# Transformer layer with stick-breaking attention, pooled mixing, gated feed-forward and embedding gate

A Trainium2 kernel in Tile, and a series of changes to it. Each change is traced through the code, then its result is given.

The kernel projects 32 sample and 2048 prompt tokens in three pairs of column blocks (`WS`): `prep` transposes each input block and splits it into high and low F32R parts, and `mm3` forms each product with three matmuls. Keys, queries, values and pooled features go to the DRAM scratch tensors `KS`, `QS`, `VS` and `HX`. Attention runs per query group and head through `part_a` (scores, sigmoids, running product), `part_b` (transposes) and `part_c` (value matmuls), and its normalised result goes to `HX` as well. The `rest` phase then loads `HX` and `XT` per block pair and runs the remaining products. Pools with fixed slot counts hold all tiles; semaphores and slots are derived from the tile accesses, only the tensor engine keeps the written order, and small follow-up work is delayed through `defer` and `tick`.

## The inputs

The reference program's inputs, by name, type and shape:

~~~text
x_prompt: float32 [1, 2048, 1024]
x_sample: float32 [1, 32, 1024]
cache_k: float32 [1, 1, 8, 256, 64]
cache_v: float32 [1, 1, 8, 256, 64]
state_pool: float32 [1, 1, 15, 512]
p_prompt: float32 [1, 1, 2048, 256]
p_sample: float32 [1, 1, 32, 256]
g_mix: float32 [1, 1024]
w_in: float32 [1, 1024, 2048]
g_sb_out: float32 [1, 512]
w_pool: float32 [1, 4, 128, 128]
pool_scale: float32 [1, 512]
w_out: float32 [1, 1024, 1024]
g_ffn: float32 [1, 1024]
w_ffn_gate: float32 [1, 1024, 2816]
w_ffn_up: float32 [1, 1024, 2816]
w_ffn_down: float32 [1, 2816, 1024]
g_ple: float32 [1, 1024]
w_ple: float32 [1, 256, 1024]
w_ple_gate: float32 [1, 1024, 1024]
g_final: float32 [1024]
~~~

## The kernel

This version passes the check below. Parts that the changes do not touch are left out, as marked.

~~~python
import collections
from contextlib import ExitStack
import concourse.bass as bass
import concourse.tile as tile
from concourse import mybir
from concourse._compat import with_exitstack
from concourse.masks import make_identity
F32 = mybir.dt.float32
F32R = mybir.dt.float32r
AF = mybir.ActivationFunctionType
ALU = mybir.AluOpType
PSUM = bass.MemoryType.PSUM
DRAM = bass.MemoryType.DRAM
D = 1024
KC = D // 128
SEQ = 2048
DSEQ = 32
PAST = 256
T_ALL = DSEQ + SEQ
NH = 8
HD = 64
SBW = 512
WINS = (2, 4, 8, 16)
HIST = 15
DFF = 2816
NF = DFF // 128
PLE = 256
EPS = 1e-6
G = 4
WB = ((0, 288), (288, 384), (672, 384), (1056, 384), (1440, 384), (1824, 256))
WS = ((0, 1), (2, 3), (4, 5))
WMAX = 384
OB = ((0, 336), (336, 336), (672, 352), (1024, 352), (1376, 352), (1728, 352))
OS = ((0, 1), (2, 3), (4, 5))
OMAX = 352
LAGB, LAGC = 2, 2
NEED = (2, 4, 6)
RAW_BUFS, W_BUFS, LOOK = 3, 3, 1
HX_AHEAD = 2
BETA_BUFS = 7
BG_EVERY = 2
GPW, SQ_AT = 0, 2
BUBBLE = 8.0
TS_COST = 4.0
LAGE = (1, 3, 6)
PREP_LEAD, PREP_COST = 3, 0.5
ACT_SLOTS, X_SLOTS = 26, 20
RATES = (1.1, 1.2, 0.9, 0.9, 0.9)
def MANUAL(nc):
    return {mybir.EngineType.PE}
def pieces(c0, n):
    out, off = [], 0
    if c0 == 0:
        out.append((0, DSEQ))
        off = DSEQ
    while off < n:
        out.append((off, min(128, n - off)))
        off += 128
    return out
@with_exitstack
def stickbreak_step(
# ... lines 62 to 67 left out
):
    nc = tc.nc
    V, S, GP, T = nc.vector, nc.scalar, nc.gpsimd, nc.tensor
    def dma(out, in_):
        if out.dtype == F32R:
            out = out.bitcast(F32)
        if in_.dtype == F32R:
            in_ = in_.bitcast(F32)
        nc.sync.dma_start(out=out, in_=in_)
    const = ctx.enter_context(tc.tile_pool(name="const", bufs=1))
    dram = ctx.enter_context(tc.tile_pool(name="scratch", bufs=1, space=DRAM))
    wpool = ctx.enter_context(tc.tile_pool(name="wpool", bufs=1))
    small = ctx.enter_context(tc.tile_pool(name="small", bufs=4))
    ap = ctx.enter_context(tc.tile_pool(name="att", bufs=1))
    ps_mm = ctx.enter_context(tc.tile_pool(name="ps_mm", bufs=3, space=PSUM))
    ps_x = ctx.enter_context(tc.tile_pool(name="ps_x", bufs=1, space=PSUM))
    ps_z = ctx.enter_context(tc.tile_pool(name="ps_z", bufs=1, space=PSUM))
    ps_tp = ctx.enter_context(tc.tile_pool(name="ps_tp", bufs=2, space=PSUM))
    ps_av = ctx.enter_context(tc.tile_pool(name="ps_av", bufs=1, space=PSUM))
    uid = [0]
    def nm(s):
        uid[0] += 1
        return f"{s}_{uid[0]}"
    phase = {"rest": False, "mm": 0, "av": 0}
    def av_bank():
        phase["av"] += 1
        pool = ps_x if phase["av"] % 2 and not phase["rest"] else ps_av
        return pool.tile([128, 512], F32, tag="x" if pool is ps_x else "av", name=nm("av"))
    def mm_bank():
        phase["mm"] += 1
        if phase["rest"] and phase["mm"] % 4 == 0:
            return ps_x.tile([128, 512], F32, tag="x", name=nm("mm"))
        return ps_mm.tile([128, 512], F32, tag="mm", name=nm("mm"))
    def tp_bank():
        return ps_tp.tile([128, 512], F32, tag="tp", name=nm("tp"))
    ident = const.tile([128, 128], F32, name="ident")
    make_identity(nc, ident)
    ones = const.tile([128, 1], F32, name="ones")
    GP.memset(ones, 1.0)
    zeros = const.tile([128, 384], F32, name="zeros")
    GP.memset(zeros, 0.0)
    mhalf = const.tile([128, 4], F32, name="mhalf")
    GP.memset(mhalf, -0.5)
    gt = const.tile([128, 32], F32, name="gt")
    goff = {"mix": 0, "ffn": 8, "ple": 16, "sb": 24, "pool": 28}
    def load_gains(keys):
        c0 = goff[keys[0][0]]
        m = sum(src.shape[-1] for _, src in keys) // 128
        gains = const.tile([m, 128], F32, name=nm("gains"))
        for key, src in keys:
            c = goff[key] - c0
            dma(gains[c:c + src.shape[-1] // 128, :], src.rearrange("a (c p) -> (a c) p", p=128))
        def turn():
            bank = tp_bank()
            T.transpose(bank[:, :m], gains, ident[:m, :m])
            S.copy(gt[:, c0:c0 + m], bank[:, :m])
        return turn
    def gcol(key, c):
        return gt[:, goff[key] + c:goff[key] + c + 1]
    recip = const.tile([128, 4, 15], F32, name="recip")
    for g, w in enumerate(WINS):
        GP.memset(recip[:, g, :], 1.0 / w)
        for j in range(w - 1):
            GP.memset(recip[:, g, j:j + 1], 1.0 / (j + 1))
    wp_hi = const.tile([128, 4, 128], F32R, name="wp_hi")
    wp_lo = const.tile([128, 4, 128], F32R, name="wp_lo")
    def split(src, hi, lo):
        S.copy(hi, src)
        V.tensor_sub(lo, src, hi.bitcast(F32))
    wplan = collections.deque()
    wready = collections.deque()
    def wunit():
        while wplan and len(wready) <= LOOK:
            src, a, b, eng = wplan.popleft()
            raw = wpool.tile([128, a, b], F32, tag="wraw", name=nm("wraw"), bufs=RAW_BUFS)
            dma(raw, src)
            hi = wpool.tile([128, a, b], F32R, tag="whi", name=nm("whi"), bufs=W_BUFS)
            lo = wpool.tile([128, a, b], F32R, tag="wlo", name=nm("wlo"), bufs=W_BUFS)
            S.copy(hi, raw)
            eng.tensor_sub(lo, raw, hi.bitcast(F32))
            wready.append((hi, lo))
        return wready.popleft()
    def kmaj(src):
        return src.rearrange("(k p) f -> p k f", p=128)
    def plan_col(w, c, eng=V):
        wplan.append((kmaj(w[0, :, c:c + 128]), KC, 128, eng))
    def kpart(w, k, c0=0, c1=128):
        return (w[0][:, k, c0:c1], w[1][:, k, c0:c1])
    def mm3(ps, a, b, first=True, last=True):
        T.matmul(ps, a[0], b[0], start=first, stop=False)
        T.matmul(ps, a[0], b[1], start=False, stop=False)
        T.matmul(ps, a[1], b[0], start=False, stop=last)
    deferred = []
    def defer(n, fn):
        deferred.append([n, fn])
    def tick(all_=False):
        for d in list(deferred):
            d[0] -= 1
            if d[0] <= 0 or all_:
                deferred.remove(d)
                d[1]()
    def flush():
        while deferred:
            tick(True)
    def gemm(ps, terms):
        n = len(terms)
        w = ps.shape[-1]
        for i, (a, b) in enumerate(terms):
            mm3(ps, a, b, i == 0, i == n - 1)
            if i % 2 == 1 and i < n - 1:
                yield 6 * w / 2400.0
        tick()
        yield (2 - n % 2) * 3 * w / 2400.0
    def col_sums(accs, tiles, dim):
        nt = len(tiles)
        ss = small.tile([128, 4], F32, tag="ss", name=nm("ss"))
# ... lines 184 to 198 left out
    def rsqrt_cols(ms, nt):
        r = small.tile([128, 4], F32, tag="r", name=nm("r"))
        GP.tensor_tensor(r[:, :nt], ms[:, :nt], mhalf[:, :nt], op=ALU.pow)
        return r
    def bcast(r, tiles, n, out):
        bank = tp_bank()
        c0 = tiles[0][0]
        for i, (off, wd) in enumerate(tiles):
            T.matmul(bank[:, off - c0:off - c0 + wd], r[:wd, i:i + 1].broadcast_to([wd, 128]), ident[:wd, :wd],
                     start=True, stop=True)
        S.copy(out, bank[:, :n])
    XT = dram.tile([KC, 128, T_ALL], F32, name="xt")
    KS = dram.tile([NH, 128, T_ALL], F32R, name="ks")
    QS = dram.tile([2, 4, 128, T_ALL], F32R, name="qs")
    VS = dram.tile([T_ALL, NH, 128], F32R, name="vs")
    HX = dram.tile([2, KC, 128, T_ALL], F32R, name="hx")
    KSC = dram.tile([NH, 128, PAST], F32R, name="ksc")
    VSC = dram.tile([PAST, NH, 128], F32R, name="vsc")
    def store_k(ks, c, c0, c1, uu):
        for e in range(2):
            dma(ks[2 * c + e, :, c0:c1].rearrange("(a p) n -> p a n", a=2), uu[64 * e:64 * e + 64])
    def rows(c, wd, sample, prompt):
        if c < DSEQ:
            return sample[c:c + wd, :]
        return prompt[c - DSEQ:c - DSEQ + wd, :]
    halo_prev = [None]
    def open_block_pair(sup, xpool, pool):
# ... lines 226 to 228 left out
        def load_x(b):
            for i, (off, wd) in enumerate(st["TL"][b]):
                tag, bufs = ("yt", 2) if b == 1 and i > 0 else ("xn", 4)
                xn = pool.tile([128, D], F32, tag=tag, name=nm("xn"), bufs=bufs)
                dma(xn[:wd, :], rows(st["C0"][b] + off, wd, x_sample[0], x_prompt[0]))
                st["xs"][b].append(xn)
        load_x(sup[0])
        if sup[0] == 0:
            load_gains((("mix", g_mix),))()
            st["load"] = lambda: load_x(sup[1])
        else:
            load_x(sup[1])
        def prep(b, c):
            n, c0 = st["N"][b], st["C0"][b]
            hh, hl = (xpool.tile([128, WMAX], F32R, tag=t, name=nm(t), bufs=16 + HX_AHEAD)[:, :n] for t in ("hh", "hl"))
            st["hx"][b].append((hh, hl))
            spare = ((ps_av, "av"), (ps_x, "x"), (ps_z, "z"))
            if sup[0] == 0 and c % 5 > 1:
                p, tag = spare[c % 5 - 2]
                bank = p.tile([128, 512], F32, tag=tag, name=nm("prep"))
            else:
                bank = tp_bank()
            for i, (off, wd) in enumerate(st["TL"][b]):
                T.transpose(bank[:, off:off + wd], st["xs"][b][i][:wd, c * 128:(c + 1) * 128], ident[:wd, :wd])
            xt = pool.tile([128, WMAX], F32, tag="xt", name=nm("xt"), bufs=2)[:, :n]
            S.activation(hh, bank[:, :n], AF.Copy, scale=gcol("mix", c))
            V.scalar_tensor_tensor(out=hl, in0=bank[:, :n], scalar=gcol("mix", c),
                                   in1=hh.bitcast(F32), op0=ALU.mult, op1=ALU.subtract)
            V.tensor_copy(xt, bank[:, :n])
            dma(XT[c, :, c0:c0 + n], xt)
        for b in sup:
            for c in range(KC):
                st["queue"].append(lambda b=b, c=c: prep(b, c))
        return st
    def project(sup, pool, st, following):
        N, C0, TL, hx, xs = (st[k] for k in ("N", "C0", "TL", "hx", "xs"))
        r, rbc = {}, {}
        def tmp(b, tag, bufs=2, dt=F32):
            return pool.tile([128, WMAX], dt, tag=tag, name=nm(tag), bufs=bufs)[:, :N[b]]
        def pair(b):
            return st["xpool"].tile([128, 2, WMAX], F32R, tag="uu", name=nm("uu"), bufs=3)[:, :, :N[b]]
        def ahead(b, k):
            while len(hx[b]) <= k:
                st["queue"].popleft()()
        def squares(b):
            ss = small.tile([128, 4], F32, tag="ss", name=nm("ss"))
            if TL[b][0][1] < 128:
                GP.memset(ss, 1.0)
            for i, (off, wd) in enumerate(TL[b]):
                junk = pool.tile([128, D], mybir.dt.bfloat16, tag="kn", name=nm("junk"), bufs=3)
                S.activation(junk[:wd, :], xs[b][i][:wd, :], AF.Square, accum_out=ss[:wd, i:i + 1])
            nt = len(TL[b])
            V.tensor_scalar(ss[:, :nt], ss[:, :nt], 1.0 / D, EPS, op0=ALU.mult, op1=ALU.add)
            r[b] = rsqrt_cols(ss, nt)
        def x_rbc(b):
            rbc[b] = tmp(b, "rbc", 2)
            bcast(r[b], TL[b], N[b], rbc[b])
        def proj_terms(w, b):
            return [(kpart(w, k), hx[b][k]) for k in range(KC)]
# ... lines 288 to 297 left out
        L = {b: HIST + N[b] + (HIST if b == 0 else 0) for b in sup}
# ... lines 299 to 301 left out
        if first:
            sp = pool.tile([HIST, 512], F32, tag="kn", name=nm("sp"), bufs=3)
# ... lines 304 to 307 left out
        hist = {b: pool.tile([HIST, 512], F32, tag="kn", name=nm("hist"), bufs=3) for b in hist_of}
# ... lines 309 to 311 left out
        def pooled(b, g, ps):
            w = WINS[g]
            up = pool.tile([128, WMAX + 2 * HIST], F32, tag="up", name=nm("up"), bufs=2)[:, :L[b]]
# ... lines 315 to 325 left out
            while sh < w:
                nx = pool.tile([128, WMAX + 2 * HIST], F32, tag="win", name=nm("win"), bufs=2)[:, :L[b]]
# ... lines 328 to 340 left out
            if b in hist_of:
                def tail():
                    bank = tp_bank()
                    h0 = hist_of[b][1]
                    T.transpose(bank[:HIST, :128], up[:, h0:h0 + HIST], ident)
                    S.copy(hist[b][:, g * 128:(g + 1) * 128], bank[:HIST, :128])
                    if g == 3:
                        dma(hist_of[b][0], hist[b])
                defer(1, tail)
            def group_map():
                ps = mm_bank()[:, :N[b]]
                mm3(ps, (wp_hi[:, g, :], wp_lo[:, g, :]), (dh, dl))
                if g == 0:
                    yt[b] = pool.tile([128, 4, WMAX], F32, tag="yt", name=nm("yt"), bufs=2)[:, :, :N[b]]
                S.copy(yt[b][:, g, :], ps)
                if g == 0:
                    S.activation(acc[b], ps, AF.Square)
                else:
                    sq = tmp(b, "sq", 1)
                    S.activation(sq, ps, AF.Square)
                    GP.tensor_add(acc[b], acc[b], sq)
                if g == 3:
                    defer(2, lambda: pool_norm(b))
            defer(2, group_map)
        def pool_norm(b):
            rp = col_sums([acc[b]], TL[b], SBW)
            def rest():
                rpb = tmp(b, "sq", 1)
                bcast(rp, TL[b], N[b], rpb)
                for g in range(4):
                    u = tmp(b, "u", 3)
                    V.scalar_tensor_tensor(out=u, in0=yt[b][:, g, :], scalar=gcol("pool", g), in1=rpb,
                                           op0=ALU.mult, op1=ALU.mult)
                    uu = pair(b)
                    split(u, uu[:, 0], uu[:, 1])
                    dma(HX[:, 4 + g, :, C0[b]:C0[b] + N[b]].rearrange("a p n -> p a n"), uu)
            defer(2, rest)
        halo.update({sup[0] - 1: halo_prev[0]})
        for b in sup:
            halo[b] = pool.tile([128, 4, HIST], F32, tag="halo", name=nm("halo"), bufs=3)
        halo_prev[0] = halo[sup[-1]]
        b0, b1 = sup
        def with_prep(b, ps, w):
            for k in range(KC):
                ahead(b, min(KC - 1, k + PREP_LEAD))
                if k == SQ_AT:
                    squares(b)
                mm3(ps, kpart(w, k), hx[b][k], k == 0, k == KC - 1)
                yield PREP_COST
            tick()
# ... lines 391 to 396 left out
        if first:
            raw = pool.tile([128, 4, 128], F32, tag="kn", name=nm("raw"), bufs=3)
            dma(raw, w_pool[0].rearrange("g c d -> c g d"))
            split(raw, wp_hi, wp_lo)
            turn = load_gains((("ffn", g_ffn), ("ple", g_ple), ("sb", g_sb_out), ("pool", pool_scale)))
        w1 = wunit()
        ps01 = mm_bank()[:, :N[b0]]
        for i, cost in enumerate(gemm(ps01, proj_terms(w1, b0))):
            if i < 4:
                st["queue"].popleft()()
# ... lines 407 to 425 left out
        def v_out(b, i, half, ps):
            off, wd = TL[b][i]
            v32 = pool.tile([128, 256], F32, tag="u", name=nm("v32"), bufs=3)
            S.activation(v32[:wd, :], ps, AF.Copy, scale=r[b][:wd, i:i + 1])
            vhl = pool.tile([128, 4, 2, HD], F32R, tag="vhl", name=nm("vhl"), bufs=2)
            v4 = v32.rearrange("p (h d) -> p h d", d=HD)
            split(v4[:wd], vhl[:wd, :, 0, :], vhl[:wd, :, 1, :])
            c = C0[b] + off
            dma(VS[c:c + wd, 4 * half:4 * half + 4, :], vhl[:wd].rearrange("p h a d -> p h (a d)"))
            dst, t0 = (nv_s[0, 0], 0) if c == 0 else (nv_p[0, 0], c - DSEQ)
            dma(dst[4 * half:4 * half + 4, t0:t0 + wd, :].rearrange("h t d -> t h d"), v4[:wd])
# ... lines 437 to 447 left out
        def k_out(b, c, u):
            tl = TL[b]
            bank = tp_bank()
            kn = pool.tile([128, 4, 2, HD], F32, tag="kn", name=nm("kn"), bufs=3)
            for i, (off, wd) in enumerate(tl):
                T.transpose(bank[:wd, i * 128:(i + 1) * 128], u[:, off:off + wd], ident)
            f, nt = 0, len(tl)
            kf = kn.rearrange("p t h d -> p (t h d)")
            if b == 0:
                S.copy(kf[:DSEQ, :128], bank[:DSEQ, :128])
                dma(nk_s[0, 0, 2 * c:2 * c + 2].rearrange("h t d -> t h d"), kn[:DSEQ, 0])
                f = 1
            S.copy(kf[:, 128 * f:128 * nt], bank[:, 128 * f:128 * nt])
            t0 = C0[b] + tl[f][0] - DSEQ
            for e in range(2):
                dma(nk_p[0, 0, 2 * c + e, t0:t0 + 128 * (nt - f), :].rearrange("(t p) d -> p t d", p=128),
                    kn[:, f:nt, e, :])
        for c in range(8):
            isk = c < 4
            c = c % 4
            w = wunit()
            if not isk and c == 1:
                nxt = following()
            for b in sup:
                ps = mm_bank()[:, :N[b]]
                yield from gemm(ps, proj_terms(w, b))
                if not isk and c >= 2 and nxt and len(nxt["queue"]) > 16 - HX_AHEAD:
                    nxt["queue"].popleft()()
                u = tmp(b, "u", 3)
                V.tensor_mul(u, ps, rbc[b])
                uu = pair(b)
                split(u, uu[:, 0], uu[:, 1])
                c0, c1 = C0[b], C0[b] + N[b]
                if isk:
                    store_k(KS, c, c0, c1, uu)
                    defer(1, lambda b=b, c=c, u=u: k_out(b, c, u))
                else:
                    dma(QS[:, c, :, c0:c1].rearrange("a p n -> p a n"), uu)
        flush()
    def cache_prep(xpool, pool):
        cks = []
        for t in range(PAST // 128):
            ck = pool.tile([128, NH, HD], F32, tag="xn", name=nm("ck"), bufs=4)
            dma(ck, cache_k[0, 0, :, t * 128:(t + 1) * 128, :].rearrange("h p d -> p h d"))
            cks.append(ck.rearrange("p h d -> p (h d)"))
        for t in range(PAST // 128):
            cv = pool.tile([128, NH, HD], F32, tag="xn", name=nm("cv"), bufs=4)
            dma(cv, cache_v[0, 0, :, t * 128:(t + 1) * 128, :].rearrange("h p d -> p h d"))
            vhl = pool.tile([128, NH, 2, HD], F32R, tag="xn", name=nm("cvhl"), bufs=4)
            split(cv, vhl[:, :, 0, :], vhl[:, :, 1, :])
            dma(VSC[t * 128:(t + 1) * 128], vhl.rearrange("p h a d -> p h (a d)"))
        def keys(c):
            bank = tp_bank()
            for t in range(PAST // 128):
                T.transpose(bank[:, t * 128:(t + 1) * 128], cks[t][:, c * 128:(c + 1) * 128], ident)
            uu = xpool.tile([128, 2, WMAX], F32R, tag="uu", name=nm("uu"), bufs=3)[:, :, :PAST]
            split(bank[:, :PAST], uu[:, 0], uu[:, 1])
            store_k(KSC, c, 0, PAST, uu)
        for c in range(4):
            defer(2 + c, lambda c=c: keys(c))
    def attn_units(gi, qc, qws, segs):
        w = sum(qws)
        qo = [sum(qws[:i]) for i in range(len(qws))]
        attT = ap.tile([128, 4, w], F32, tag="attT", name=nm("attT"), bufs=1)
        def finish_head(h, av):
            hr = slice(64 * (h % 2), 64 * (h % 2) + 64)
            bot = ap.tile([128, w], F32, tag="bot", name=nm("bot"), bufs=3)
            S.copy(bot[hr, :], av[64:128, :w])
            V.tensor_add(attT[hr, h // 2, :], av[0:64, :w], bot[hr, :])
        rel = list(zip(qo, qws))
        box = {}
        def norm0():
            acc = box["acc"] = ap.tile([128, w], F32, tag="bot", name=nm("aacc"), bufs=3)
            S.activation(acc, attT[:, 0, :], AF.Square)
            for c in range(1, 4):
                sq = ap.tile([128, w], F32, tag="bot", name=nm("sq"), bufs=3)
                S.activation(sq, attT[:, c, :], AF.Square)
                GP.tensor_add(acc, acc, sq)
        def norm1():
            box["r"] = col_sums([box["acc"]], rel, SBW)
        def norm2():
            rb = ap.tile([128, w], F32, tag="bot", name=nm("arb"), bufs=3)
            bcast(box["r"], rel, w, rb)
            for c in range(4):
                u = ap.tile([128, w], F32, tag="bot", name=nm("u"), bufs=3)
                V.scalar_tensor_tensor(out=u, in0=attT[:, c, :], scalar=gcol("sb", c), in1=rb,
                                       op0=ALU.mult, op1=ALU.mult)
                aa = ap.tile([128, 2, w], F32R, tag="aa", name=nm("aa"), bufs=3)
                split(u, aa[:, 0], aa[:, 1])
                dma(HX[:, c, :, qc:qc + w].rearrange("a p n -> p a n"), aa)
            astate["done"] = gi
        for h in range(NH):
            hr = slice(64 * (h % 2), 64 * (h % 2) + 64)
            hd = {"prev": [None] * len(qws)}
            def load_q(h=h, hr=hr, hd=hd):
                t = hd["q"] = ap.tile([128, 2, w], F32R, tag="q", name=nm("q"), bufs=2)
                for half in range(2):
                    dma(t[64 * half:64 * half + 64], QS[:, h // 2, hr, qc:qc + w].rearrange("a p n -> p a n"))
            for si, (ks, vs, kc, kws, diag) in enumerate(segs):
                wk = sum(kws)
                un = {}
                def load(un=un, h=h, hd=hd, ks=ks, vs=vs, kc=kc, kws=kws, wk=wk):
                    if "q" not in hd:
                        load_q(h, slice(64 * (h % 2), 64 * (h % 2) + 64), hd)
                    kt = un["k"] = ap.tile([128, wk], F32R, tag="kt", name=nm("kt"), bufs=3)
                    dma(kt, ks[h, :, kc:kc + wk])
                    vt = un["v"] = ap.tile([128, len(kws), 128], F32R, tag="vt", name=nm("vt"), bufs=3)
                    dma(vt[:kws[0]], vs[kc:kc + wk, h, :].rearrange("(t p) a -> p t a", p=kws[0]))
                    un["b"] = []
                def part_a(i, un=un, hd=hd, kws=kws, wk=wk, diag=diag):
                    qw = qws[i]
                    wi = sum(kws[:i + 1]) if diag else wk
                    qsl = slice(qo[i], qo[i] + qw)
                    z = ps_z.tile([128, 512], F32, tag="z", name=nm("z"))
                    for e in range(2):
                        T.matmul(z[:qw, :wi], hd["q"][:, e, qsl], un["k"][:, :wi], start=(e == 0), stop=(e == 1))
                    beta = ap.tile([128, 384], F32, tag="beta", name=nm("beta"), bufs=BETA_BUFS)
                    keep = ap.tile([128, 385], F32, tag="keep", name=nm("keep"), bufs=5)
                    S.activation(keep[:qw, :wi], z[:qw, :wi], AF.Sigmoid, scale=-0.125)
                    S.activation(beta[:qw, :wi], z[:qw, :wi], AF.Sigmoid, scale=0.125)
                    if diag:
                        for t, fill in ((keep, 1.0), (beta, 0.0)):
                            blk = t[:qw, wi - kws[i]:wi]
                            GP.affine_select(out=blk, in_=blk, pattern=[[-1, kws[i]]],
                                             compare_op=ALU.is_gt, fill=fill, base=0,
                                             channel_multiplier=1)
                        GP.memset(keep[:qw, wi:wi + 1], 1.0)
                        init = 1.0
                    else:
                        pv = hd["prev"][i]
                        GP.tensor_copy(keep[:qw, wi:wi + 1], pv[:qw, 0:1])
                        init = pv[:qw, 0:1]
                    rev = keep[:qw, wi - 1::-1]
                    V.tensor_tensor_scan(rev, rev, zeros[:qw, :wi], initial=init, op0=ALU.mult, op1=ALU.add)
                    V.tensor_mul(beta[:qw, :wi], beta[:qw, :wi], keep[:qw, 1:wi + 1])
                    hd["prev"][i] = keep
                    un["b"].append(beta)
                def part_b(j, un=un, kws=kws, diag=diag):
                    k0, kw = sum(kws[:j]), kws[j]
                    i0 = j if diag else 0
                    f0 = qo[i0]
                    bank = tp_bank()
                    for i in range(i0, len(qws)):
                        T.transpose(bank[:kw, qo[i]:qo[i] + qws[i]], un["b"][i][:qws[i], k0:k0 + kw],
                                    ident[:qws[i], :qws[i]])
                    aa = ap.tile([128, 2, w], F32R, tag="aa", name=nm("aa"), bufs=3)
                    ah, al = aa[:, 0], aa[:, 1]
                    split(bank[:kw, f0:w], ah[:kw, f0:w], al[:kw, f0:w])
                    un["a", j] = (ah, al, f0, kw)
                def part_c(j, un=un, hd=hd, h=h, si=si, kws=kws):
                    if si == 0 and j == 0:
                        hd["av"] = av_bank()
                    av = hd["av"]
                    ah, al, f0, kw = un["a", j]
                    end = si == len(segs) - 1 and j == len(kws) - 1
                    T.matmul(av[:, f0:w], un["v"][:kw, j, :], ah[:kw, f0:w], start=(si == 0 and j == 0), stop=False)
                    T.matmul(av[:, f0:w], un["v"][:kw, j, :], al[:kw, f0:w], start=False, stop=end)
                    if end:
                        finish_head(h, av)
                end = si == len(segs) - 1 and h == NH - 1
                m = len(qws)
                cost = m * (m + 1) / 2 if diag else m * len(kws)
                yield (load, [lambda i=i, f=part_a: f(i) for i in range(m)],
                       [(lambda j=j, f=part_b: f(j), lambda j=j, f=part_c: f(j)) for j in range(len(kws))],
                       [norm0, norm1, norm2] if end else [], TS_COST if qws[0] < 128 else cost)
    astate = {"done": -1}
    GROUPS = [(0, [DSEQ])] + [(c0 + (DSEQ if c0 == 0 else 0), [128] * ((n if c0 else n - DSEQ) // 128)) for c0, n in WB]
    def all_units():
        prior = []
        for gi, (qc, qws) in enumerate(GROUPS):
            need = (0, 0, 0, 1, 1, 2, 2)[gi]
            if gi == 0:
                segs = [(KS, VS, 0, [DSEQ], True), (KSC, VSC, 0, [128, 128], False)]
            else:
                seg = (KS, VS, qc, qws)
                segs = [seg + (True,)] + [s + (False,) for s in reversed(prior)]
                prior.append(seg)
            for u in attn_units(gi, qc, qws, segs):
                yield (need, gi) + u
    def attention():
        pb, pc, pe = collections.deque(), collections.deque(), collections.deque()
        s = 0
        def late(limit):
            while pc and pc[0][0] <= s:
                pc.popleft()[1]()
            k = 0
            while pb and pb[0][0] <= s and k < limit:
                _, fb, fc, ends = pb.popleft()
                fb()
# ... lines 637 to 674 left out
    def step():
        try:
            att["next"] = next(att["gen"])
        except StopIteration:
            att["gen"] = None
# ... lines 680 to 697 left out
    def rest(sup, pool, apool):
        N = {b: OB[b][1] for b in sup}
        C0 = {b: OB[b][0] for b in sup}
        TL = {b: pieces(*OB[b]) for b in sup}
        def tmp(b, tag, bufs=2):
            return pool.tile([128, OMAX], F32, tag=tag, name=nm(tag), bufs=bufs)[:, :N[b]]
        def slot(b):
            return apool.tile([128, 2, OMAX], F32R, tag="as", name=nm("as"), bufs=ACT_SLOTS)[:, :, :N[b]]
        X, h, acc, rbc, mix = {}, {}, {}, {}, {}
        def xslot(b, c):
            x = pool.tile([128, OMAX], F32, tag="xs", name=nm("xs"), bufs=X_SLOTS)[:, :N[b]]
            dma(x, XT[c, :, C0[b]:C0[b] + N[b]])
            return x
        def load_mix(b):
            mix[b] = []
            for c in range(KC):
                p = slot(b)
                dma(p, HX[:, c, :, C0[b]:C0[b] + N[b]].rearrange("a p n -> p a n"))
                mix[b].append((p[:, 0], p[:, 1]))
        def square(b, c, eng=GP):
            if c == 0:
                S.activation(acc[b], X[b][c], AF.Square)
            else:
                sq = tmp(b, "sq", 1)
                S.activation(sq, X[b][c], AF.Square)
                eng.tensor_add(acc[b], acc[b], sq)
        def ready_h(b, c, key):
            p = slot(b)
            hi, lo = p[:, 0], p[:, 1]
            S.activation(hi, X[b][c], AF.Copy, scale=gcol(key, c))
            V.scalar_tensor_tensor(out=lo, in0=X[b][c], scalar=gcol(key, c),
                                   in1=hi.bitcast(F32), op0=ALU.mult, op1=ALU.subtract)
            h[b].append((hi, lo))
            square(b, c)
        def norm1(b):
            rbc[b, "r"] = col_sums([acc[b]], TL[b], D)
        def norm2(b):
            rbc[b] = tmp(b, "rbc", 2)
            bcast(rbc[b, "r"], TL[b], N[b], rbc[b])
        groups = [[0, 1]] + [list(range(f0, f0 + G)) for f0 in range(2, NF, G)]
        def plan_down(fs):
            n = 1024 // len(fs)
            for c in range(0, D, n):
                wplan.append((kmaj(w_down[0, fs[0] * 128:(fs[-1] + 1) * 128, c:c + n]), len(fs), n, V))
# ... lines 742 to 753 left out
        def h_terms(w, b):
            return [(kpart(w, k), h[b][k]) for k in range(KC)]
# ... lines 756 to 772 left out
        def evac_gate(b, pg):
            t1 = tmp(b, "t1")
            V.tensor_mul(t1, pg, rbc[b])
            sg = tmp(b, "sg")
            S.activation(sg, t1, AF.Sigmoid)
            return t1, sg
        def gate_up(f):
# ... lines 780 to 808 left out
            gvals[f] = out
        def down(fs, last):
            ng = len(fs)
            oc_n = 8 // ng
# ... lines 813 to 825 left out
        def embed_load(b):
            pns[b] = []
            for (off, wd) in TL[b]:
                pn = pool.tile([128, PLE], F32, tag="pn", name=nm("pn"), bufs=4)
                dma(pn[:wd], rows(C0[b] + off, wd, p_sample[0, 0], p_prompt[0, 0]))
                pns[b].append(pn)
        def embed_in(b):
            pT[b] = [(p[:, 0], p[:, 1]) for p in (slot(b), slot(b))]
            for c in range(2):
                bank = tp_bank()
                for i, (off, wd) in enumerate(TL[b]):
                    T.transpose(bank[:, off:off + wd], pns[b][i][:wd, c * 128:(c + 1) * 128], ident[:wd, :wd])
                split(bank[:, :N[b]], *pT[b][c])
            if b == sup[0]:
                embed_load(sup[1])
# ... lines 841 to 848 left out
        for b in sup:
            h[b] = []
            acc[b] = tmp(b, "acc", 2)
        embed_load(sup[0])
        yield from down(pend, True)
        b0, b1 = sup
        tail = sup == OS[-1]
        def embed_weight(oc):
            raw = pool.tile([128, 2, 128], F32, tag="pw", name=nm("pw"), bufs=1)
            dma(raw, kmaj(w_ple[0, :, oc * 128:(oc + 1) * 128]))
            p = apool.tile([128, 2, 2, 128], F32R, tag="as", name=nm("we"), bufs=ACT_SLOTS)
            split(raw, p[:, 0], p[:, 1])
            return p[:, 0], p[:, 1]
        def gated(b, oc, we, pg):
            pe = mm_bank()[:, :N[b]]
            yield from gemm(pe, [(kpart(we, k), pT[b][k]) for k in range(2)])
            if oc == 0:
                if b == b1 and not tail:
                    norm2(b1)
                acc[b] = tmp(b, "acc", 2)
            t1, sg = evac_gate(b, pg)
            t2 = tmp(b, "t2")
            V.tensor_mul(t2, sg, pe)
            V.tensor_add(X[b][oc], X[b][oc], t2)
            if not (tail and b == b1 and oc == KC - 1):
                square(b, oc, V if tail and not (b == b1 and oc == KC - 2) else GP)
        def embed_pair():
            for oc in range(KC):
                wg, we = wunit(), embed_weight(oc)
                pgs = {}
                for b in sup:
                    pgs[b] = mm_bank()[:, :N[b]]
                    yield from gemm(pgs[b], h_terms(wg, b))
                    if oc == 0:
                        norm1(b)
                        if b == b1:
                            norm2(b0)
                        embed_in(b)
                        yield 0.8
                for b in sup:
                    yield from gated(b, oc, we, pgs[b])
        def embed_single(b):
            held = None
            for oc in range(KC):
                wg, we = wunit(), embed_weight(oc)
                pg = mm_bank()[:, :N[b]]
                yield from gemm(pg, h_terms(wg, b))
                if b == b0 and oc < 2:
                    norm1(sup[oc])
                    if oc == 1:
                        norm2(b0)
                    embed_in(sup[oc])
                if b == b0 and oc == 2:
# ... lines 902 to 909 left out
        def back(bank, b, i, oc):
            off, wd = TL[b][i]
            T.transpose(bank[:wd, oc % 4 * 128:(oc % 4 + 1) * 128], X[b][oc][:, off:off + wd], ident)
        def last_left(i):
            if i == 0:
                left.append(gain_row())
            off, wd = TL[b1][i]
            bank = (ps_av, ps_z)[i % 2].tile([128, 512], F32, tag=("av", "z")[i % 2], name=nm("left"))
            for oc in range(4):
                back(bank, b1, i, oc)
            o = apool.tile([128, 512], F32, tag="as", name=nm("o"), bufs=ACT_SLOTS)
            V.tensor_mul(o[:wd], bank[:wd, :], left[0][:wd, :512])
            left.append(o)
        def last_final():
# ... lines 924 to 934 left out
            for i, (off, wd) in enumerate(TL[b]):
# ... lines 936 to 939 left out
                o = apool.tile([128, 512], F32, tag="as", name=nm("o"), bufs=ACT_SLOTS)
# ... lines 941 to 943 left out
        def gain_row():
            gfin = wpool.tile([128, D], F32, tag="wraw", name=nm("gfin"), bufs=RAW_BUFS)
            dma(gfin, g_final.rearrange("(a d) -> a d", a=1).broadcast_to([128, D]))
            return gfin
        def finals(bs):
# ... lines 949 to 955 left out
            for b in bs:
                for i, (off, wd) in enumerate(TL[b]):
                    for half in range(2):
                        if tail:
                            o = apool.tile([128, 512], F32, tag="as", name=nm("o"), bufs=ACT_SLOTS)
                        else:
                            o = pool.tile([128, 512], F32, tag="o", name=nm("o"), bufs=3)
# ... lines 963 to 981 left out
    with tc.manual_schedule(engines=MANUAL(nc)):
        with tc.tile_pool(name="proj", bufs=1) as pool, tc.tile_pool(name="projx", bufs=1) as xpool:
            opened = {0: open_block_pair(WS[0], xpool, pool)}
            def following(i):
                if i < len(WS):
                    opened[i] = open_block_pair(WS[i], xpool, pool)
                return opened.get(i)
# ... lines 989 to 991 left out
        with tc.tile_pool(name="rest", bufs=1, reuse_waits="tile") as apool,                 tc.tile_pool(name="restx", bufs=1, reuse_waits="tile") as pool:
            for i, sup in enumerate(OS):
                drive(rest(sup, pool, apool), RATES[2 + i], 2)
_INS = ['x_prompt', 'x_sample', 'cache_k', 'cache_v', 'state_pool', 'p_prompt', 'p_sample',
        'g_mix', 'w_in', 'g_sb_out', 'w_pool', 'pool_scale', 'w_out', 'g_ffn', 'w_ffn_gate',
        'w_ffn_up', 'w_ffn_down', 'g_ple', 'w_ple', 'w_ple_gate', 'g_final']
_OUTS = [((1, SEQ, D), 'float32'), ((1, DSEQ, D), 'float32'),
# ... lines 999 to 1002 left out
def kernel(**inputs):
# ... lines 1004 to 1010 left out
    for name in _INS:
        a = _np.ascontiguousarray(inputs[name])
        arrays[f"in_{name}_dram"] = a
        args.append(nc.dram_tensor(f"in_{name}_dram", a.shape, _mybir.dt.from_np(a.dtype), kind="ExternalInput").ap())
    for i, (shape, dtype) in enumerate(_OUTS):
        dt = _mybir.dt.from_np(_np.dtype(dtype))
        args.append(nc.dram_tensor(f"out_{i}_dram", shape, dt, kind="ExternalOutput").ap())
# ... lines 1018 to 1022 left out
~~~

## The check

Each version is built for the chip and then run in the instruction-level simulator with its race detector on. The run must end, and the outputs must be finite and agree with the reference within bounds. A version can fail by a data race (a PSUM bank conflict among them), a semaphore race, a deadlock, NaN or inf, wrong values, a read of memory that it has not written, or a refusal by the build. The simulator fills memory that was never written with NaN and refuses most reads of bytes that still belong to an earlier tile. Tile gives a tile its slot at its first write; tiles of one tag take their slots in the order in which the code first writes them, while other ready work may be reordered; a deadlock over slots is found when the kernel is built.

## Change 1, to the kernel above

This one passes the check and is taken as given; some later changes start from it.

~~~diff
--- before.py
+++ after.py
@@ -39,10 +39,13 @@
 HX_AHEAD = 2
 BETA_BUFS = 7
 BG_EVERY = 2
+XT_ACT = (1, 3, 5, 7)
+HAND_OVER = 3
 GPW, SQ_AT = 0, 2
 BUBBLE = 8.0
 TS_COST = 4.0
-LAGE = (1, 3, 6)
+LAGE = (1, 3, 6, 7, 8, 9, 10)
+PN_STEP = 1
 PREP_LEAD, PREP_COST = 3, 0.5
 ACT_SLOTS, X_SLOTS = 26, 20
 RATES = (1.1, 1.2, 0.9, 0.9, 0.9)
@@ -88,17 +91,18 @@
     def nm(s):
         uid[0] += 1
         return f"{s}_{uid[0]}"
-    phase = {"rest": False, "mm": 0, "av": 0}
+    phase = {"rest": False, "mm": 0, "tp": 0}
     def av_bank():
-        phase["av"] += 1
-        pool = ps_x if phase["av"] % 2 and not phase["rest"] else ps_av
-        return pool.tile([128, 512], F32, tag="x" if pool is ps_x else "av", name=nm("av"))
+        return ps_av.tile([128, 512], F32, tag="av", name=nm("av"))
     def mm_bank():
         phase["mm"] += 1
         if phase["rest"] and phase["mm"] % 4 == 0:
             return ps_x.tile([128, 512], F32, tag="x", name=nm("mm"))
         return ps_mm.tile([128, 512], F32, tag="mm", name=nm("mm"))
     def tp_bank():
+        phase["tp"] += 1
+        if not phase["rest"] and phase["tp"] % 3 == 0:
+            return ps_x.tile([128, 512], F32, tag="x", name=nm("tp"))
         return ps_tp.tile([128, 512], F32, tag="tp", name=nm("tp"))
     ident = const.tile([128, 128], F32, name="ident")
     make_identity(nc, ident)
@@ -254,7 +258,10 @@
             S.activation(hh, bank[:, :n], AF.Copy, scale=gcol("mix", c))
             V.scalar_tensor_tensor(out=hl, in0=bank[:, :n], scalar=gcol("mix", c),
                                    in1=hh.bitcast(F32), op0=ALU.mult, op1=ALU.subtract)
-            V.tensor_copy(xt, bank[:, :n])
+            if sup[0] > 0 and c in XT_ACT:
+                S.copy(xt, bank[:, :n])
+            else:
+                V.tensor_copy(xt, bank[:, :n])
             dma(XT[c, :, c0:c0 + n], xt)
         for b in sup:
             for c in range(KC):
@@ -367,13 +374,15 @@
             def rest():
                 rpb = tmp(b, "sq", 1)
                 bcast(rp, TL[b], N[b], rpb)
-                for g in range(4):
-                    u = tmp(b, "u", 3)
-                    V.scalar_tensor_tensor(out=u, in0=yt[b][:, g, :], scalar=gcol("pool", g), in1=rpb,
-                                           op0=ALU.mult, op1=ALU.mult)
-                    uu = pair(b)
-                    split(u, uu[:, 0], uu[:, 1])
-                    dma(HX[:, 4 + g, :, C0[b]:C0[b] + N[b]].rearrange("a p n -> p a n"), uu)
+                def scaled():
+                    for g in range(4):
+                        u = tmp(b, "u", 3)
+                        V.scalar_tensor_tensor(out=u, in0=yt[b][:, g, :], scalar=gcol("pool", g), in1=rpb,
+                                               op0=ALU.mult, op1=ALU.mult)
+                        uu = pair(b)
+                        split(u, uu[:, 0], uu[:, 1])
+                        dma(HX[:, 4 + g, :, C0[b]:C0[b] + N[b]].rearrange("a p n -> p a n"), uu)
+                defer(1, scaled)
             defer(2, rest)
         halo.update({sup[0] - 1: halo_prev[0]})
         for b in sup:
@@ -473,16 +482,20 @@
                 yield from gemm(ps, proj_terms(w, b))
                 if not isk and c >= 2 and nxt and len(nxt["queue"]) > 16 - HX_AHEAD:
                     nxt["queue"].popleft()()
-                u = tmp(b, "u", 3)
+                if last and not isk and c >= HAND_OVER:
+                    u = ap.tile([128, WMAX], F32, tag="bot", name=nm("u"), bufs=3)[:, :N[b]]
+                    uu = ap.tile([128, 2, WMAX], F32R, tag="aa", name=nm("aa"), bufs=3)[:, :, :N[b]]
+                else:
+                    u, uu = tmp(b, "u", 3), pair(b)
                 V.tensor_mul(u, ps, rbc[b])
-                uu = pair(b)
                 split(u, uu[:, 0], uu[:, 1])
                 c0, c1 = C0[b], C0[b] + N[b]
                 if isk:
-                    store_k(KS, c, c0, c1, uu)
+                    defer(1, lambda c=c, c0=c0, c1=c1, uu=uu: store_k(KS, c, c0, c1, uu))
                     defer(1, lambda b=b, c=c, u=u: k_out(b, c, u))
                 else:
-                    dma(QS[:, c, :, c0:c1].rearrange("a p n -> p a n"), uu)
+                    defer(1, lambda c=c, c0=c0, c1=c1, uu=uu:
+                          dma(QS[:, c, :, c0:c1].rearrange("a p n -> p a n"), uu))
         flush()
     def cache_prep(xpool, pool):
         cks = []
@@ -528,14 +541,16 @@
         def norm2():
             rb = ap.tile([128, w], F32, tag="bot", name=nm("arb"), bufs=3)
             bcast(box["r"], rel, w, rb)
-            for c in range(4):
-                u = ap.tile([128, w], F32, tag="bot", name=nm("u"), bufs=3)
-                V.scalar_tensor_tensor(out=u, in0=attT[:, c, :], scalar=gcol("sb", c), in1=rb,
-                                       op0=ALU.mult, op1=ALU.mult)
-                aa = ap.tile([128, 2, w], F32R, tag="aa", name=nm("aa"), bufs=3)
-                split(u, aa[:, 0], aa[:, 1])
-                dma(HX[:, c, :, qc:qc + w].rearrange("a p n -> p a n"), aa)
-            astate["done"] = gi
+            box["rb"] = rb
+        def norm3(c):
+            u = ap.tile([128, w], F32, tag="bot", name=nm("u"), bufs=3)
+            V.scalar_tensor_tensor(out=u, in0=attT[:, c, :], scalar=gcol("sb", c), in1=box["rb"],
+                                   op0=ALU.mult, op1=ALU.mult)
+            aa = ap.tile([128, 2, w], F32R, tag="aa", name=nm("aa"), bufs=3)
+            split(u, aa[:, 0], aa[:, 1])
+            dma(HX[:, c, :, qc:qc + w].rearrange("a p n -> p a n"), aa)
+            if c == 3:
+                astate["done"] = gi
         for h in range(NH):
             hr = slice(64 * (h % 2), 64 * (h % 2) + 64)
             hd = {"prev": [None] * len(qws)}
@@ -609,7 +624,7 @@
                 cost = m * (m + 1) / 2 if diag else m * len(kws)
                 yield (load, [lambda i=i, f=part_a: f(i) for i in range(m)],
                        [(lambda j=j, f=part_b: f(j), lambda j=j, f=part_c: f(j)) for j in range(len(kws))],
-                       [norm0, norm1, norm2] if end else [], TS_COST if qws[0] < 128 else cost)
+                       [norm0, norm1, norm2] + [lambda c=c: norm3(c) for c in range(4)] if end else [], TS_COST if qws[0] < 128 else cost)
     astate = {"done": -1}
     GROUPS = [(0, [DSEQ])] + [(c0 + (DSEQ if c0 == 0 else 0), [128] * ((n if c0 else n - DSEQ) // 128)) for c0, n in WB]
     def all_units():
@@ -871,7 +886,7 @@
             V.tensor_mul(t2, sg, pe)
             V.tensor_add(X[b][oc], X[b][oc], t2)
             if not (tail and b == b1 and oc == KC - 1):
-                square(b, oc, V if tail and not (b == b1 and oc == KC - 2) else GP)
+                square(b, oc, V if tail else GP)
         def embed_pair():
             for oc in range(KC):
                 wg, we = wunit(), embed_weight(oc)
~~~

## Change 2, on top of change 1

~~~diff
--- before.py
+++ after.py
@@ -374,15 +374,15 @@
             def rest():
                 rpb = tmp(b, "sq", 1)
                 bcast(rp, TL[b], N[b], rpb)
-                def scaled():
-                    for g in range(4):
-                        u = tmp(b, "u", 3)
-                        V.scalar_tensor_tensor(out=u, in0=yt[b][:, g, :], scalar=gcol("pool", g), in1=rpb,
-                                               op0=ALU.mult, op1=ALU.mult)
-                        uu = pair(b)
-                        split(u, uu[:, 0], uu[:, 1])
-                        dma(HX[:, 4 + g, :, C0[b]:C0[b] + N[b]].rearrange("a p n -> p a n"), uu)
-                defer(1, scaled)
+                def part(g):
+                    u = tmp(b, "u", 3)
+                    V.scalar_tensor_tensor(out=u, in0=yt[b][:, g, :], scalar=gcol("pool", g), in1=rpb,
+                                           op0=ALU.mult, op1=ALU.mult)
+                    uu = pair(b)
+                    split(u, uu[:, 0], uu[:, 1])
+                    dma(HX[:, 4 + g, :, C0[b]:C0[b] + N[b]].rearrange("a p n -> p a n"), uu)
+                for g in range(4):
+                    defer(PN_STEP * g, lambda g=g: part(g))
             defer(2, rest)
         halo.update({sup[0] - 1: halo_prev[0]})
         for b in sup:
~~~

The change replaces the single deferred `scaled` loop in `pool_norm` by four `part(g)` calls deferred by `PN_STEP * g` ticks. Two things are to be checked: whether `rpb`, in the one-slot `sq` tag, can stay live until `part(3)` without blocking work that its release needs, and whether the `u` and `uu` tiles of the parts get slots in their new order among the projection's tiles.

`rpb = tmp(b, "sq", 1)` takes the only `sq` slot and is read by all four parts, so it is released only after `part(3)`. `tick` walks `list(deferred)`, a copy, so new entries wait for the next tick. Delays 0 and 1 both fire there, delay 2 on the second tick and delay 3 on the third. Both blocks run the same `defer(2, ...)` chain and each `gemm` ends in one `tick()`. The calls of `pooled` are left out, but where a weight is used on `b0` and then on `b1`, as in the K and Q loop, `rest` of `b1` falls one tick after `rest` of `b0`. There it is listed ahead of the parts of `b0`, and its `S.copy(out, bank[:, :n])` waits for the slot that `b0`'s `rpb` holds.

One tick later the order is `part(2)` of `b0`, then `part(0)` and `part(1)` of `b1`; `part(3)` of `b0` follows a tick after that. Tiles of tag `u` are first written in this order. So `part(3)` of `b0` stands behind `part(0)` of `b1`, which reads `b1`'s `rpb`, which waits for `b0`'s `rpb`, which only `part(3)` of `b0` releases. The circle is closed.

Verdict: it deadlocks.

Result: the version deadlocked.

~~~text
DeadlockException: Deadlock detected!
Tile sq_232_1104 (needed by I-1109, InstTensorCopy from kernel.py::213) is waiting for a slot of tag 'sq' of pool 'proj' (bufs=1); all of that tag's slots are held by sq_227_1066.
Tile whi_277_1371 (needed by I-1373, InstTensorCopy from kernel.py::150) is waiting for a slot of tag 'whi' of pool 'wpool' (bufs=3); all of that tag's slots are held by whi_194_843, whi_241_1131, whi_244_1137.
Tile wraw_313_1623 (needed by I-1624, InstDMACopy from kernel.py::79) is waiting for a slot of tag 'wraw' of pool 'wpool' (bufs=3); all of that tag's slots are held by wraw_276_1369, wraw_287_1447, wraw_300_1535.
Tile mm_267_1273 (needed by I-1274, InstMatmult from kernel.py::161) is waiting for a slot of tag 'mm' of pool 'ps_mm' (bufs=3); all of that tag's slots are held by mm_246_1141, mm_255_1191, mm_262_1235.
[cut]
~~~

## Change 3, on top of change 1

~~~diff
--- before.py
+++ after.py
@@ -44,8 +44,7 @@
 GPW, SQ_AT = 0, 2
 BUBBLE = 8.0
 TS_COST = 4.0
-LAGE = (1, 3, 6, 7, 8, 9, 10)
-PN_STEP = 1
+LAGE = (1, 3, 6, 6, 6, 6, 6)
 PREP_LEAD, PREP_COST = 3, 0.5
 ACT_SLOTS, X_SLOTS = 26, 20
 RATES = (1.1, 1.2, 0.9, 0.9, 0.9)
@@ -108,7 +107,7 @@
     make_identity(nc, ident)
     ones = const.tile([128, 1], F32, name="ones")
     GP.memset(ones, 1.0)
-    zeros = const.tile([128, 384], F32, name="zeros")
+    zeros = const.tile([128, 1], F32, name="zeros")
     GP.memset(zeros, 0.0)
     mhalf = const.tile([128, 4], F32, name="mhalf")
     GP.memset(mhalf, -0.5)
@@ -482,12 +481,9 @@
                 yield from gemm(ps, proj_terms(w, b))
                 if not isk and c >= 2 and nxt and len(nxt["queue"]) > 16 - HX_AHEAD:
                     nxt["queue"].popleft()()
-                if last and not isk and c >= HAND_OVER:
-                    u = ap.tile([128, WMAX], F32, tag="bot", name=nm("u"), bufs=3)[:, :N[b]]
-                    uu = ap.tile([128, 2, WMAX], F32R, tag="aa", name=nm("aa"), bufs=3)[:, :, :N[b]]
-                else:
-                    u, uu = tmp(b, "u", 3), pair(b)
+                u = tmp(b, "u", 3)
                 V.tensor_mul(u, ps, rbc[b])
+                uu = pair(b)
                 split(u, uu[:, 0], uu[:, 1])
                 c0, c1 = C0[b], C0[b] + N[b]
                 if isk:
@@ -593,7 +589,7 @@
                         GP.tensor_copy(keep[:qw, wi:wi + 1], pv[:qw, 0:1])
                         init = pv[:qw, 0:1]
                     rev = keep[:qw, wi - 1::-1]
-                    V.tensor_tensor_scan(rev, rev, zeros[:qw, :wi], initial=init, op0=ALU.mult, op1=ALU.add)
+                    V.tensor_tensor_scan(rev, rev, zeros[:qw].broadcast_to([qw, wi]), initial=init, op0=ALU.mult, op1=ALU.add)
                     V.tensor_mul(beta[:qw, :wi], beta[:qw, :wi], keep[:qw, 1:wi + 1])
                     hd["prev"][i] = keep
                     un["b"].append(beta)
~~~

The change takes every Q-projection `u` and `uu` from the projection pools again, sets the `norm3` lags to 6 and broadcasts a one-column `zeros`. Two things are to be checked: whether the last block's `u` and `uu` tiles get slots and are read by their deferred `QS` stores before their pools close, and whether the broadcast `zeros` gives the scan `wi` zeros per partition.

`u` comes from `tmp(b, "u", 3)` and `uu` from `pair(b)`, three slots each. For a Q block `u` is read only by `split`, so it is free once `S.copy` and `V.tensor_sub` are done. `uu` is read by the `QS` store under `defer(1, ...)`, which runs in the `tick()` ending the next `gemm`, before the loop's next `pair(b)` is filled. The loop has one `uu` pending and leaves two slots. Each lambda binds its own `c`, `c0`, `c1` and `uu` as defaults, so it stores the right tile. After the last block no `gemm` follows in the loop, but `project` ends in `flush()`, whose `tick(True)` calls every remaining entry whatever its count. The last store is therefore traced by `project` itself, whose pools its tiles come from.

`zeros` is now [128, 1] and `GP.memset(zeros, 0.0)` fills all of it. `broadcast_to([qw, wi])` repeats that column with step 0, so partition p reads its own single element `wi` times. Every value added by the scan is a written 0.0.

Verdict: it passes the check.

Result: the version passed the check.

## Change 4, on top of change 1

~~~diff
--- before.py
+++ after.py
@@ -44,8 +44,7 @@
 GPW, SQ_AT = 0, 2
 BUBBLE = 8.0
 TS_COST = 4.0
-LAGE = (1, 3, 6, 7, 8, 9, 10)
-PN_STEP = 1
+LAGE = (1, 3, 6, 6, 6, 6, 6)
 PREP_LEAD, PREP_COST = 3, 0.5
 ACT_SLOTS, X_SLOTS = 26, 20
 RATES = (1.1, 1.2, 0.9, 0.9, 0.9)
@@ -108,7 +107,7 @@
     make_identity(nc, ident)
     ones = const.tile([128, 1], F32, name="ones")
     GP.memset(ones, 1.0)
-    zeros = const.tile([128, 384], F32, name="zeros")
+    zeros = const.tile([128, 1], F32, name="zeros")
     GP.memset(zeros, 0.0)
     mhalf = const.tile([128, 4], F32, name="mhalf")
     GP.memset(mhalf, -0.5)
@@ -593,7 +592,7 @@
                         GP.tensor_copy(keep[:qw, wi:wi + 1], pv[:qw, 0:1])
                         init = pv[:qw, 0:1]
                     rev = keep[:qw, wi - 1::-1]
-                    V.tensor_tensor_scan(rev, rev, zeros[:qw, :wi], initial=init, op0=ALU.mult, op1=ALU.add)
+                    V.tensor_tensor_scan(rev, rev, zeros[:qw].broadcast_to([qw, wi]), initial=init, op0=ALU.mult, op1=ALU.add)
                     V.tensor_mul(beta[:qw, :wi], beta[:qw, :wi], keep[:qw, 1:wi + 1])
                     hd["prev"][i] = keep
                     un["b"].append(beta)
~~~

The change sets the last five `LAGE` entries to 6, removes `PN_STEP`, and shrinks `zeros` to one column that the scan reads through `broadcast_to`. Two things are to be checked: whether the scan sees an initialised zero for each of its `wi` elements, and whether `norm2` and the four `norm3` calls, now at one lag, run in order with enough `bot` and `aa` slots.

`zeros` is [128, 1], and `GP.memset(zeros, 0.0)` writes every row. `zeros[:qw].broadcast_to([qw, wi])` steps 0 along the free dimension, so all `wi` reads in a partition return its one written element. Both scan inputs start at partition 0, so the hang that the Trainium skill ("VectorE: DVE Perf Modes") ties to inputs in different quadrants does not arise.

The yielded list names `norm2` before `norm3(0)` to `norm3(3)`, and its seven steps meet seven `LAGE` entries, the last five equal to 6. Taken in list order at one lag, they repeat the order of the first kernel's single `norm2`, which has lag 6 and passes, and `box["rb"]` is set before it is read. `rb` takes one of three `bot` slots until `norm3(3)`. Each `u` is read only by its `split`, and each `aa` only by that `split` and its own `HX` store, so slots come back without tensor-engine work. No step lies between `norm2` and `norm3(3)` any more, so no `finish_head` of the next group can take a `bot` slot there while it waits for `attT`.

Verdict: it passes the check.

Result: the version passed the check.

## Change 5, on top of change 4

~~~diff
--- before.py
+++ after.py
@@ -623,7 +623,7 @@
                 cost = m * (m + 1) / 2 if diag else m * len(kws)
                 yield (load, [lambda i=i, f=part_a: f(i) for i in range(m)],
                        [(lambda j=j, f=part_b: f(j), lambda j=j, f=part_c: f(j)) for j in range(len(kws))],
-                       [norm0, norm1, norm2] + [lambda c=c: norm3(c) for c in range(4)] if end else [], TS_COST if qws[0] < 128 else cost)
+                       [norm0, norm1, norm2] if end else [], TS_COST if qws[0] < 128 else cost)
     astate = {"done": -1}
     GROUPS = [(0, [DSEQ])] + [(c0 + (DSEQ if c0 == 0 else 0), [128] * ((n if c0 else n - DSEQ) // 128)) for c0, n in WB]
     def all_units():
@@ -885,7 +885,7 @@
             V.tensor_mul(t2, sg, pe)
             V.tensor_add(X[b][oc], X[b][oc], t2)
             if not (tail and b == b1 and oc == KC - 1):
-                square(b, oc, V if tail else GP)
+                square(b, oc, V if tail and not (b == b1 and oc == KC - 2) else GP)
         def embed_pair():
             for oc in range(KC):
                 wg, we = wunit(), embed_weight(oc)
~~~

The change shortens the list of end-of-group steps to `norm0`, `norm1` and `norm2`, and moves one tail `square` addition back to GpSimd. Two things are to be checked: whether `HX[:, 0:4]` is written and `astate["done"]` set for every query group before they are used, and whether the GpSimd addition into `acc[b1]` is ordered with its neighbours.

`norm2` ends with `box["rb"] = rb` and stores nothing. The printed stores into `HX` are two: `pool_norm` writes index `4 + g`, which is 4 to 7, and `norm3(c)` writes index `c`, which is 0 to 3. The list of end steps was the place that called `norm3`, and it now stops at `norm2`. So no attention result reaches `HX`, for any of the seven query groups, and `astate["done"] = gi`, which stands under `if c == 3:` in `norm3`, is not executed: `done` keeps -1.

`rest` still reads all of it. `load_mix` runs `c` over `range(KC)`, and for `OB[0] = (0, 336)` its first DMA reads `HX[:, 0, :, 0:336]`, 2 × 128 × 336 elements, none of them written. The simulator holds NaN in unwritten DRAM scratch, so this load already brings in nothing else. Whatever else those bytes held, attention would still be missing from the result.

The GpSimd addition is harmless: `acc[b1]` is a tracked SBUF tile, so its neighbours wait for it.

Verdict: it produces NaN or inf.

Result: the version produced NaN or inf.

~~~text
NonfiniteError: hx_133 has 86016 nan elements, 100%
~~~
